# A change to a kernel

A Trainium2 kernel in raw Bass. Each change is traced through the code before it is run; then its result is given, and at the end why.

## The inputs

From the reference program:

~~~python
D_MODEL = 2048
BATCH = 1
SEQ = 512
DEPTH = 2
DEC_BATCH = 1
DEC_SEQ = 64
PAST_LEN = 256
CHUNK = 64
D_MIX = D_MODEL
HEAD_DIM = 128
D_LRU = D_MIX // 2
LRU_BLOCKS = 8
LRU_BLOCK = D_LRU // LRU_BLOCKS
CONV_W = 4
LRU_C = 8.0
D_BAND = D_MIX // 4
N_BAND_HEADS = D_BAND // HEAD_DIM
BAND_PAST_CHUNKS = 8
BAND_PAST = BAND_PAST_CHUNKS * CHUNK
REL_CLIP = 256
D_DSA = D_MIX - D_LRU - D_BAND
N_DSA_HEADS = D_DSA // HEAD_DIM
N_IDX_HEADS = 16
IDX_DIM = 64
TOPK_MAX = 256
Q_BLOCK = 128
ROPE_THETA = 500000.0
ROPE_FRAC = 4
EPS = 1e-6
NEG = -1e30
SPLITS = (D_LRU, D_LRU, D_BAND, D_BAND, D_BAND, D_BAND, D_DSA, D_DSA, D_DSA, D_DSA,
          N_IDX_HEADS * IDX_DIM, IDX_DIM, N_IDX_HEADS)
D_IN = sum(SPLITS)
kernel_name = 'hybrid_streaming_encoder_step'
_drawn_inputs = setup_inputs
def setup_inputs(seed: int = 0) -> dict:
    key = jax.random.key(seed)
    ks = jax.random.split(key, 32)
    f32 = jnp.float32
    def nrm(k, shape, s):
        return jax.random.normal(k, shape, f32) * s
    band_rows = min(BAND_PAST, PAST_LEN)
    return {
        'x_prompt': nrm(ks[0], (BATCH, SEQ, D_MODEL), 1.0),
        'x_sample': nrm(ks[1], (DEC_BATCH, DEC_SEQ, D_MODEL), 1.0),
        'c_prompt': nrm(ks[2], (BATCH, D_MODEL), 1.0),
        'c_sample': nrm(ks[3], (DEC_BATCH, D_MODEL), 1.0),
        'state_conv': nrm(ks[4], (DEPTH, DEC_BATCH, CONV_W - 1, D_LRU), 1.0),
        'state_lru': nrm(ks[5], (DEPTH, DEC_BATCH, D_LRU), 0.5),
        'cache_band_k': nrm(ks[6], (DEPTH, DEC_BATCH, band_rows, N_BAND_HEADS, HEAD_DIM), 1.0),
        'cache_band_v': nrm(ks[7], (DEPTH, DEC_BATCH, band_rows, N_BAND_HEADS, HEAD_DIM), 1.0),
        'cache_dsa_k': nrm(ks[8], (DEPTH, DEC_BATCH, PAST_LEN, N_DSA_HEADS, HEAD_DIM), 1.0),
        'cache_dsa_v': nrm(ks[9], (DEPTH, DEC_BATCH, PAST_LEN, N_DSA_HEADS, HEAD_DIM), 1.0),
        'cache_dsa_idx_k': nrm(ks[10], (DEPTH, DEC_BATCH, PAST_LEN, IDX_DIM), 1.0),
        'g_norm': 1.0 + nrm(ks[11], (DEPTH, D_MODEL), 0.02),
        'w_ada': nrm(ks[12], (DEPTH, D_MODEL, 3 * D_MODEL), 0.5 * D_MODEL ** -0.5),
        'b_ada': nrm(ks[13], (DEPTH, 3 * D_MODEL), 0.02),
        'w_in': nrm(ks[14], (DEPTH, D_MODEL, D_IN), D_MODEL ** -0.5),
        'conv_w': nrm(ks[15], (DEPTH, CONV_W, D_LRU), CONV_W ** -0.5),
        'conv_b': nrm(ks[16], (DEPTH, D_LRU), 0.02),
        'w_rg': nrm(ks[17], (DEPTH, LRU_BLOCKS, LRU_BLOCK, LRU_BLOCK), LRU_BLOCK ** -0.5),
        'b_rg': nrm(ks[18], (DEPTH, D_LRU), 0.02),
        'w_ig': nrm(ks[19], (DEPTH, LRU_BLOCKS, LRU_BLOCK, LRU_BLOCK), LRU_BLOCK ** -0.5),
        'b_ig': nrm(ks[20], (DEPTH, D_LRU), 0.02),
        'lru_lambda': jax.random.uniform(ks[21], (DEPTH, D_LRU), f32, 4.3, 9.0),
        'rel_bias': nrm(ks[22], (DEPTH, N_BAND_HEADS, 2 * REL_CLIP + 1), 0.5),
        'g_branch': 1.0 + nrm(ks[23], (DEPTH, D_MIX), 0.02),
        'w_out': nrm(ks[24], (DEPTH, D_MIX, D_MODEL), D_MIX ** -0.5),
        'g_final': 1.0 + nrm(ks[25], (D_MODEL,), 0.02),
    }
def setup_inputs(seed=0):
    import zlib
    import numpy as np
    out = dict(_drawn_inputs(seed))
    spreads = {}
    factors = {'b_rg': 8.0, 'b_ig': 7.882, 'g_branch': 6.601, 'g_final': 2.725}
    for name, (base, spread) in spreads.items():
        noise = np.random.default_rng([zlib.crc32(name.encode()), seed]).standard_normal(out[name].shape)
        drawn = base * np.exp(spread * noise) if base else spread * noise
        out[name] = __import__('jax').numpy.asarray(drawn.astype(out[name].dtype))
    for name, factor in factors.items():
        out[name] = (out[name] * factor).astype(out[name].dtype)
    return out
~~~

## The kernel

This version passes the check below. Parts that the changes do not touch are left out, as marked.

~~~python
from contextlib import ExitStack
import concourse.bass as bass
import numpy as np
from concourse import mybir
F32 = mybir.dt.float32
F32R = mybir.dt.float32r
BF16 = mybir.dt.bfloat16
ALU = mybir.AluOpType
ACT = mybir.ActivationFunctionType
AX = mybir.AxisListType
P = 128
D_MODEL, SEQ, DEC, PAST, DEPTH = 2048, 512, 64, 256, 2
KT = D_MODEL // P
T = SEQ + DEC
HALF = T // 2
# ... lines 16 to 18 left out
CHUNK, CONV_W, EPS, NEG, TAKEN = 64, 4, 1e-6, -1e30, -3e38
# ... lines 20 to 24 left out
QI = 1
LRU = QI + 8
HEAD = LRU + 2 * G
OUT = HEAD + 8 * 4
# ... lines 29 to 49 left out
NS = PAST + DEC
# ... lines 51 to 53 left out
ACC = {1: 0, 2: 256, 3: 640, 4: 1152}
SEL = {0: 0, 1: 128, 2: 384, 3: 768, 4: 1280}
NK = {0: 128, 1: 256, 2: 384, 3: 512, 4: NS}
# ... lines 57 to 61 left out
def build(nc, inp, out, scratch):
    with ExitStack() as ctx:
# ... lines 64 to 84 left out
        acc = sb("acc", [P, 1472])
# ... lines 86 to 88 left out
        top8 = sb("top8", [P, 3, 8])
# ... lines 90 to 94 left out
        ident = sb("ident", [P, P])
# ... lines 96 to 99 left out
        vec2_of = [sb(f"vec2_{n}", [P, 48]) for n in range(DEPTH)]
# ... lines 101 to 135 left out
        vrow_of = [v[:, 0:2 * P].rearrange("p (a n) -> p a n", a=2) for v in (acc, qi_raw)]
# ... lines 137 to 156 left out
        misc = ctx.enter_context(nc.psum_tensor("misc", [P, 4, 512], F32))
        s_ps = [misc[:, 0, :], misc[:, 1, :]]
        t_ps = misc[:, 2, :]
        o_ps = misc[:, 3, :]
# ... lines 161 to 165 left out
        xt_read = sem("xt_read")
# ... lines 167 to 174 left out
        sel_ready = sem("sel_ready")
# ... lines 176 to 201 left out
        evac = sem("evac")
# ... lines 203 to 213 left out
        t_read = sem("t_read", 1)
# ... lines 215 to 238 left out
        rel_out = sem("rel_out")
# ... lines 240 to 246 left out
        def hold(eng, s, value):
            eng.wait_ge(s, value + start[s.name])
            if not isinstance(value, int):
                eng.sem_inc(ticks, 1)
# ... lines 251 to 265 left out
        def key_cols(b):
            return slice(0, NK[b]) if b < 4 else slice(SEQ, KEYS)
        PARTS = ((0, SEQ, 0), (SEQ, T, 1))
        T_EV = 3 + 8 * 8 + 4
# ... lines 270 to 275 left out
        def _(sp):
            for s, n in started:
                sp.sem_inc(s, n)
            for dst, src in (
                (ident[:, :], inp["ident"]),
                (c_row[0:KT], inp["c_prompt"].rearrange("a (r p) -> (a r) p", p=P)),
                (c_row[KT:2 * KT], inp["c_sample"].rearrange("a (r p) -> (a r) p", p=P)),
            ):
                sp.dma_start(dst, src).then_inc(c_in, 16)
            sp.dma_start(ones[:, :], inp["ones"]).then_inc(ones_in, 16)
            for i in range(10):
                b, slot, cols = i % 5, i % 5, slice(i // 5 * XC, (i // 5 + 1) * XC)
                if i >= 5:
                    sp.wait_ge(xt_read, 2 * (i - 4))
                src = inp["x_prompt"][0, b * P:(b + 1) * P, cols] if b < 4 else inp["x_sample"][0][:, cols]
                sp.dma_start(x_row[slot][0:src.shape[0], :], src).then_inc(x_in[slot], 16)
            for dst, src in (
                (swap_i[:, :], inp["swap_i"]), (swap_d[:, :], inp["swap_d"]),
                (lbf[0:8, 0:384], inp["rel_bias"].rearrange("l h n -> (l h) n")[:, REL - P + 1:]),
            ):
                sp.dma_start(dst, src).then_inc(const_in, 16)
            def load_front(l, n):
# ... lines 298 to 300 left out
                sp.dma_start(raw[:, n % RING, :, 0:w], inp["w_in"][l].rearrange("(k p) n -> p k n", p=P)
                             [:, c * KC:(c + 1) * KC, col:col + w]).then_inc(raw_in[n % RING], 16)
            w_ada = inp["w_ada"][0].rearrange("(k p) n -> p k n", p=P)
            for j in range(HALF_ROWS):
                col = (j // 2 + j % 2 * (KT // KC)) * AB
                for s in range(4):
                    if j > 0:
# ... lines 308 to 316 stand in the diff
                w = inp["w_ada"][layer].rearrange("(k p) n -> p k n", p=P)
                n = LATE_AT[l] + i
                if i == 0:
# ... lines 320 to 325 left out
            for l in range(DEPTH):
                w_in = inp["w_in"][l].rearrange("(k p) n -> p k n", p=P)
                w_out = inp["w_out"][l].rearrange("(k p) n -> p k n", p=P)
                def load(w, t, col, width=P, cs=range(4)):
                    for c in cs:
                        hold(sp, lo_ready, chunk_no(l, t, c) + 1 - RING)
                        sp.dma_start(raw[:, c, :, 0:width],
                                     w[:, c * KC:(c + 1) * KC, bass.ds(col, width)]).then_inc(raw_in[c], 16)
# ... lines 334 to 338 left out
                sp.dma_start(rope[:, :, :], inp["rope_i"]).then_inc(rope_in, 16)
                sp.dma_start(ci[:, :, :], inp["cache_dsa_idx_k"][l, 0].rearrange("(b p) n -> p b n", p=P))\
# ... lines 341 to 348 left out
                for g in range(G):
                    load(w_in, LRU + 2 * g, COL_XA + g * P, cs=(0, 1))
                    if 5 + 2 * g < LATE[l]:
                        load_late(l, 5 + 2 * g)
                    load(w_in, LRU + 2 * g, COL_XA + g * P, cs=(2, 3))
                    load(w_in, LRU + 1 + 2 * g, COL_ZA + g * P, cs=(0, 1))
                    if 6 + 2 * g < LATE[l]:
                        load_late(l, 6 + 2 * g)
                    load(w_in, LRU + 1 + 2 * g, COL_ZA + g * P, cs=(2, 3))
                    hold(sp, gates_made, l * G + g)
                    sp.dma_start(w_rg[:, :], inp["w_rg"][l, g]).then_inc(gate_w_in, 16)
                    sp.dma_start(w_ig[:, :], inp["w_ig"][l, g]).then_inc(gate_w_in, 16)
                def load_head_extras(h, values):
# ... lines 362 to 364 left out
                    else:
                        hold(sp, y_neg, (l * 8 + h) * 5)
                        if h < HEADS:
                            sp.dma_start(bias, scratch["windows"][l * HEADS + h]).then_inc(bias_in, 16)
                    src = inp[f"cache_{kind}_{'v' if values else 'k'}"][l, 0, :, h % HEADS, :]
                    sp.dma_start(cv if values else ck, src.rearrange("(b p) n -> p b n", p=P))\
                        .then_inc(cv_in if values else ck_in, 16)
                for h in range(8):
# ... lines 373 to 378 left out
                    if h == HEADS - 1:
                        sp.dma_start(rope[0:32, :, :], inp["rope_d"]).then_inc(rope_in, 16)
# ... lines 381 to 392 left out
                load(w_out, OUT, 0)
                load_head_extras(7, True)
                load(w_out, OUT + 1, P)
                load(w_out, OUT + 2, 2 * P, cs=(0, 1, 2))
                hold(sp, norm_x, (l + 1) * 2 * KT)
                for s in range(4):
                    sp.dma_start(x_old[s], scratch["x_keep"][l, :, s]).then_inc(old_in[s], 16)
                load(w_out, OUT + 2, 2 * P, cs=(3,))
                load(w_out, OUT + 3, 3 * P)
                with sp.Fori(1, 4) as jj:
                    for s in range(4):
                        hold(sp, x_new, l * KT + 4 * jj + (s - 3))
                        sp.dma_start(x_old[s], scratch["x_keep"][l, :, 4 * jj + s]).then_inc(old_in[s], 16)
                        load(w_out, OUT + s + 4 * jj, jj * 512 + s * P)
            hold(sp, o_made, DEPTH * 40)
            sp.dma_start(g_row, bass.AP(inp["g_final"].tensor, 0, [[0, P], [1, D_MODEL]])).then_inc(g_in, 16)
# ... lines 409 to 422 left out
        def _(pool):
# ... lines 424 to 440 left out
            for l in range(DEPTH):
# ... lines 442 to 446 left out
                with pool.Fori(FRONT, OUT + 1) as t:
                    split(l, t)
                lower(l, KT, 0, G + HEADS)
                split(l, OUT + 1, cs=(0, 1, 2))
                lower(l, KT, G + HEADS, KT)
                split(l, OUT + 1, cs=(3,))
                with pool.Fori(OUT + 2, TILES) as t:
                    split(l, t)
        @block.tensor
        def _(pe):
            pe.wait_ge(c_in, 48)
            pe.wait_ge(psum_clear, 1)
            pe.transpose(proj[0][:, 0, 0:32], c_row, ident[0:32, 0:32]).then_inc(vec_made, 1)
            def turn_x(e):
# ... lines 461 to 464 left out
                if e >= 4:
                    pe.wait_ge(xt_read, e - 3)
                for k in range(4):
                    c = (e % 2 * 4 + k) * P
                    m = pe.transpose(misc[:, e % 4, k * P:k * P + n], x_row[slot][0:n, c:c + P],
                                     ident[0:n, 0:n])
                m.then_inc(xt_made, 1)
            def add_up(k):
                pe.wait_ge(x_squared, k + 1)
                for half in range(2):
                    m = pe.matmul(proj[0][:, half, 0:HALF], ones[:, :],
                                  squares[k % 4][:, half * HALF:(half + 1) * HALF],
                                  start=(k == 0), stop=(k == KT - 1))
                m.then_inc(square_used if k < KT - 1 else ss_made, 1)
            for e in range(12):
                turn_x(e)
            pe.wait_ge(ones_in, 16)
            pe.wait_ge(c_ready, 1)
# ... lines 483 to 490 stand in the diff
                                  start=True, stop=True)
                m.then_inc(ss_made, 1)
            def modulate(j, s):
                if s == 0 and j > 0:
                    hold(pe, ada_read, j)
                hold(pe, ada_in[s], (j + 1) * 16)
                for kk in range(KC):
                    m = pe.matmul(o_ps[32 * kk:32 * kk + 2, :], sc[:, s * KC + kk, :],
                                  ada_w[:, s, kk, :], start=(s == 0), stop=(s == 3),
                                  tile_position=(0, 32 * kk), skip_group_check=True)
                m.then_inc(ada_used, 1)
            def turn_modulation(j):
                hold(pe, ada_read, j + 1)
                if j > 1:
                    hold(pe, ada_added, j // 2)
                for i in range(AB // P):
                    m = pe.matmul(t_ps[:, 256 + j * 8 + 2 * i:258 + j * 8 + 2 * i],
# ... lines 508 to 526 stand in the diff
                        if c == 0:
                            pe.wait_ge(bank_free[b], l * USES[b] + use + 1)
                        if acts is not None:
                            pe.wait_ge(h_low_g, (l * 2 * KT + acts + (c + 1) * KC) // 2)
                            pe.wait_ge(h_low_v, (l * 2 * KT + acts + (c + 1) * KC) // 2)
                        pe.wait_ge(lo_ready, chunk_no(l, t, c) + 1 + RING)
                        for kk in range(KC):
                            k = c * KC + kk
                            for half in range(2):
                                cols = slice(half * HALF, (half + 1) * HALF)
                                dst = proj[b][0:width, half, 0:HALF]
                                pe.matmul(dst, w_hi[:, c, kk, 0:width], act_hi[:, k, cols],
                                          start=(k == 0), stop=False)
                                pe.matmul(dst, w_hi[:, c, kk, 0:width], act_lo[:, k, cols],
                                          start=False, stop=False)
                            for half in range(2):
                                cols = slice(half * HALF, (half + 1) * HALF)
                                m = pe.matmul(proj[b][0:width, half, 0:HALF], w_lo[:, c, kk, 0:width],
                                              act_hi[:, k, cols], start=False, stop=(k == KT - 1))
                        m.then_inc(chunks_used, 1)
                def quarter(n, kk):
                    c, t = n // FRONT, n % FRONT
                    k, at, w = c * KC + kk, n % RING, front_width(n)
                    if t == 0:
                        pe.wait_ge(h_low_g, l * KT + k // 2 + 1)
                        if k > 0:
                            pe.wait_ge(h_low_v, l * KT + (k + 1) // 2)
                    if n < 2:
                        pe.wait_ge(bank_free[1 - n], l * USES[1 - n] + 1)
                    if n == 2 and l > 0:
                        hold(pe, r_ready, l * 5)
                    if kk == 0:
                        pe.wait_ge(lo_ready, l * CHUNKS + n + 1 + RING)
                    for half in range(2):
                        cols = slice(half * HALF, (half + 1) * HALF)
                        dst = front[t][0:w, half, 0:HALF]
                        pe.matmul(dst, w_hi[:, at, kk, 0:w], act_hi[:, k, cols], start=(k == 0), stop=False)
                        pe.matmul(dst, w_hi[:, at, kk, 0:w], act_lo[:, k, cols], start=False, stop=False)
                    for half in range(2):
                        cols = slice(half * HALF, (half + 1) * HALF)
                        m = pe.matmul(front[t][0:w, half, 0:HALF], w_lo[:, at, kk, 0:w], act_hi[:, k, cols],
                                      start=False, stop=(k == KT - 1))
                    if kk == KC - 1:
                        m.then_inc(chunks_used, 1)
                def late_unit(i, u, b):
                    n = LATE_AT[l] + i
                    hold(pe, late_in[u], 16 * (n + 1))
                    for r in range(2):
                        for half in range(2):
                            for kk in range(KC):
                                k = r * KC + kk
                                m = pe.matmul(proj[b][32 * kk:32 * kk + 2, half, A_ROW:A_ROW + P],
                                              sc[:, u * 8 + k, :], late_w[:, u, k, half * P:(half + 1) * P],
                                              start=False, stop=(u == 1 and r == 1),
                                              tile_position=(0, 32 * kk), skip_group_check=True)
# ... lines 582 to 596 left out
                def swap(t_evac, b, perm, src, n, keys=False):
                    hold(pe, evac, l * OUT + t_evac + 1)
                    parts = ((0, 0, 0, HALF), (1, 0, HALF, T)) if not keys else \
                        ((0, 0, 0, HALF), (1, 0, HALF, SEQ), (1, SEQ - HALF, NEW_K, KEYS))
                    for half, at_, a, z in parts:
# ... lines 602 to 604 left out
                def t_event(e):
                    hold(pe, t_read, l * T_EV + e)
                def score(q, b, first=False):
                    hold(pe, roped, l * 17 + q + 2)
                    for hh in range(2):
                        e = 2 * (b - 1) + hh
                        hold(pe, idx_read, l * 64 + (8 * q + e - 3 if not first or e > 3 else 0))
                        rows = slice(64 * hh, 64 * hh + 64)
                        pe.matmul(idx_ps[e % 4][0:NQ[b], 0:NK[b]], qi_rot[rows, q_cols(b)],
                                  ki_t[rows, key_cols(b)], start=True, stop=True).then_inc(idx_made, 1)
                if l > 0:
                    hold(pe, x_whole, l)
                    hold(pe, bank_free[0], l * USES[0])
                    sum_squares(proj[0], sqx)
# ... lines 619 to 635 stand in the diff
                swap(KI, 1, swap_i[0:64, 0:64], ki_raw, 64)
                hold(pe, ci_in, (l + 1) * 16)
                hold(pe, ada_added, 4)
                t_event(0)
                for b in range(2):
                    m = pe.transpose(t_ps[0:64, b * P:(b + 1) * P], ci[:, b, :], ident[:, :])
                m.then_inc(t_made, 1)
                for kk in range(KC):
                    quarter(11, kk)
# ... lines 645 to 647 left out
                for b in range(5):
                    m = pe.transpose(t_ps[0:NQ[b], b * 80:b * 80 + 80], ki_raw[0:80, q_cols(b)],
                                     ident[0:80, 0:80])
# ... lines 651 to 653 left out
                hold(pe, t_read, l * T_EV + 2)
                hold(pe, evac, l * OUT + QI + 2)
# ... lines 656 to 682 left out
                def gates(g):
# ... lines 684 to 686 left out
                    for n, w in enumerate((w_rg, w_ig)):
# ... lines 688 to 692 left out
                def recurrent_block(g, first=False):
                    if first:
                        chunks(LRU, 1, 4, (0,))
                        score(6, 3)
                        chunks(LRU, 1, 4, (1,))
# ... lines 698 to 701 left out
                        chunks(LRU, 1, 4, (2,))
                        score(7, 1)
                        chunks(LRU, 1, 4, (3,))
                        score(7, 2)
                        chunks(LRU + 1, 0, 5, (0,))
                        score(7, 3)
                        chunks(LRU + 1, 0, 5, (1,))
                        score(7, 4)
                        late(7, 0)
                        chunks(LRU + 1, 0, 5, (2, 3))
# ... lines 712 to 802 left out
                for h in range(9):
                    for s in range(8):
# ... lines 805 to 822 left out
                        elif s == 6:
                            hold(pe, stat_ready, l + 1)
                            pe.transpose(t_ps[0:64, 0:P], stat[:, :, :].rearrange("p a g -> p (a g)"),
                                         ident[:, :]).then_inc(t_made, 1)
# ... lines 827 to 865 left out
        def _(act):
            for l in range(DEPTH):
                for n, (name, row, rows) in enumerate((
# ... lines 869 to 873 left out
                )):
                    src = inp[name][l]
# ... lines 876 to 878 left out
                    act.dma_start(vrow_of[l][row:row + rows, int(n > 6), :], src).then_inc(vec_in, 16)
# ... lines 880 to 894 left out
            for k in range(KT):
                if k % 8 == 0:
                    act.wait_ge(xt_read, 10 * (k // 8 + 1))
                hold(act, square_used, k - 3 if k > 3 else 0)
                act.activation(squares[k % 4], xy[:, k, :], ACT.Square).then_inc(x_squared, 1)
            def keep_first(c):
                act.dma_start(scratch["x_keep"][0][:, c * KC:(c + 1) * KC], xy[:, c * KC:(c + 1) * KC, :])\
# ... lines 902 to 904 left out
            act.dma_start(scratch["rows"], lbf[0:8, 0:640]).then_inc(rel_out, 16)
            for l in range(DEPTH):
# ... lines 907 to 926 left out
                def take(t, b, pairs, free):
                    for dst, src in pairs:
                        act.activation(dst, src, ACT.Copy)
                    act.drain().then_inc(evac, 1)
                    if free:
                        act.drain().then_inc(bank_free[b], 1)
                def t_take(e, pairs):
                    hold(act, t_made, l * T_EV + e + 1)
                    for dst, src in pairs:
                        act.activation(dst, src, ACT.Copy)
                    act.drain().then_inc(t_read, 1)
                for c in range(5):
# ... lines 939 to 941 left out
                        keep_first(c)
                    for n in FRONT_CHUNKS[c]:
                        upper_front(n)
# ... lines 945 to 958 stand in the diff
                upper(QI + 2, (0,))
                t_take(0, [(ki_t[64 * n:64 * n + 64, SEQ:NEW_K], t_ps[0:64, 0:2 * P]) for n in range(2)])
                upper(QI + 2, (1,))
# ... lines 962 to 971 left out
                t_take(1, [(kw_tok[:, 0:4, :], t_ps[:, 0:320].rearrange("p (b n) -> p b n", b=4)),
                           (kw_tok[0:DEC, 4, :], t_ps[0:DEC, 320:400])])
                act.dma_start(out["p_dsa_idx_k"][l, 0].rearrange("(b p) n -> p b n", p=P),
# ... lines 975 to 981 stand in the diff
                    take(QI + q, b, [(halves(qi_raw[:, :]), wide(proj[b]))], False)
                def relus(q, b, first=False):
                    for hh in range(2):
# ... lines 985 to 987 left out
                        act.activation(relu[e % 4][0:NQ[b], 0:NK[b]], idx_ps[e % 4][0:NQ[b], 0:NK[b]],
# ... lines 989 to 1017 left out
                def take_input(g):
                    tile_made(act, l, LRU + 2 * g)
                    hold(act, conv_ready, l * G + g)
                    hold(act, pad_ready, l + 1)
                    take(LRU, 1, [(lb[0][:, 3:3 + HALF], proj[1][:, 0, 0:HALF]),
                                  (lb[0][:, 3 + HALF:3 + SEQ], proj[1][:, 1, 0:SEQ - HALF]),
                                  (lb[0][:, S0 + 3:S0 + 3 + DEC], proj[1][:, 1, SEQ - HALF:HALF])], True)
                def take_gate_path(t, b, n):
# ... lines 1026 to 1028 left out
                    act.drain().then_inc(evac, 1)
                def gates(g):
                    hold(act, gates_made, l * G + g + 1)
                    hold(act, sq_used, l * SQ_U + g)
                    for n in range(2):
                        act.activation(lb[2 + n][:, 0:W].rearrange("p (a n) -> p a n", a=2),
                                       misc[:, 2 * n:2 * n + 2, 0:WH], ACT.Tanh, scale=0.5,
                                       bias=hb[:, n, bass.ds(g, 1)])
                    act.drain().then_inc(gates_read, 1)
                    act.activation(lb[4][:, 0:W], lb[2][:, 0:W], ACT.Tanh,
                                   scale=sp_[:, 4, bass.ds(g, 1)], bias=sp_[:, 4, bass.ds(g, 1)])
                    act.activation(lb[5][:, 0:W], lb[2][:, 0:W], ACT.Exp,
                                   scale=sp_[:, 5, bass.ds(g, 1)], bias=sp_[:, 5, bass.ds(g, 1)])
# ... lines 1042 to 1050 left out
                def recurrent_block(g, first=False):
                    if first:
                        upper(LRU + 1, (0,))
                        relus(6, 3)
                        upper(LRU + 1, (1,))
                        relus(6, 4)
                        upper(LRU + 1, (2,))
                        relus(7, 1)
                        upper(LRU + 1, (3,))
                        take_input(0)
                        relus(7, 2)
                        upper(LRU + 2, (0,))
                        relus(7, 3)
# ... lines 1064 to 1069 stand in the diff
                        upper(LRU + 1 + 2 * g, (2, 3))
                        take_input(g)
                        upper(LRU + 2 + 2 * g, (0, 1))
                        square_states(g - 1)
                        upper(LRU + 2 + 2 * g, (2, 3))
                    take_gate_path(LRU + 1 + 2 * g, 0, g)
# ... lines 1076 to 1078 left out
                def head_side(h, s):
                    q, k = q_t[h % 2], k_t[h % 2]
                    kind = "band" if h < HEADS else "dsa"
                    def exp(b):
                        hold(act, y_neg, l * 40 + 5 * h + b + 1)
                        x = s_sb[b % 2][0:NQ[b], 0:NK[b]]
# ... lines 1085 to 1087 left out
                    def take_turned(b, e):
                        hold(act, o_made, l * 40 + 5 * h + max(b - 1, 0))
                        if b < 4:
                            t_take(t_no(h, e), [(p_t[b % 2][:, 0:NK[b]], t_ps[:, 0:NK[b]])])
                        else:
                            t_take(t_no(h, e), [
                                (p_t[0][:, 0:2 * P].rearrange("p (b n) -> p b n", b=2)[:, :, 0:DEC],
                                 t_ps[:, 0:2 * P].rearrange("p (b n) -> p b n", b=2)[:, :, 0:DEC]),
                                (p_t[0][0:DEC, 2 * P:2 * P + DEC], t_ps[0:DEC, 2 * P:2 * P + DEC])])
                    def give(name, dst, tile):
                        act.dma_start(dst, tile).then_inc(tok_out, 16)
                    if s == 0:
                        hold(act, tok_out, l * TOK + 64 * h)
                        t_take(t_no(h, 0), [(k_tok[:, 0:4, :], t_ps.rearrange("p (b n) -> p b n", b=4))])
# ... lines 1102 to 1105 left out
                    elif s == 1:
                        t_take(t_no(h, 1), [(v_tok[:, 0:4, :], t_ps.rearrange("p (b n) -> p b n", b=4))])
# ... lines 1108 to 1115 left out
                    elif s == 4:
                        t_take(t_no(h, 4), [(k_tok[0:DEC, 4, :], t_ps[0:DEC, 0:P]),
                                        (v_tok[0:DEC, 4, :], t_ps[0:DEC, P:2 * P]),
                                        (k[:, SEQ:NEW_K], t_ps[:, 2 * P:4 * P])])
# ... lines 1120 to 1126 left out
                    elif s == 7:
# ... lines 1128 to 1130 left out
                        act.activation(sq[:, 0:SEQ], o_ps[:, 0:SEQ], ACT.Square).then_inc(o_read_a, 1)
                        if h == 7:
                            act.drain().then_inc(sq_made, 1)
                    elif s == 8:
                        hold(act, o_read_v, l * 16 + 2 * h + 2)
                        act.activation(sq[:, SEQ:T], o_ps[:, 0:DEC], ACT.Square)
                        act.drain().then_inc(o_read_a, 1)
                        act.drain().then_inc(sq_made, 1)
                def take_head(h, part):
# ... lines 1140 to 1145 left out
                    if part == 2 and h > 0:
                        hold(act, t_made, l * T_EV + t_no(h - 1, 4) + 1)
# ... lines 1148 to 1160 left out
                for h in range(9):
                    for s in range(8):
# ... lines 1163 to 1177 left out
                        elif s == 6:
                            hold(act, stat_out, l * 64)
                            t_take(2, [(stat_r[:, :], t_ps[0:64, 0:P])])
                            for n, name in enumerate(("p_conv", "p_lru", "s_conv", "s_lru")):
                                rows = slice((0, 24, 32, 56)[n], (24, 32, 56, 64)[n])
# ... lines 1183 to 1185 left out
                                act.dma_start(dst, stat_r[rows, :]).then_inc(stat_out, 16)
# ... lines 1187 to 1191 left out
                        if h == 8 and 2 <= s < 5:
                            upper(OUT + 1, (s - 2,))
# ... lines 1194 to 1201 left out
                upper(OUT + 1, (3,), more=3)
                def out_tile(j, last=False, first=False):
                    if not last and not first:
                        upper(OUT + 1 + j, range(4))
                    square(l * SQ_U + KT + 1 + j, xy[:, j, :] if isinstance(j, int)
                           else xy[:, bass.ds(j, 1), :].rearrange("p a n -> p (a n)"),
                           x_new, l * KT + j + 1)
                    act.dma_start(scratch["x_keep"][l + 1, :, j], xy[:, j, :] if isinstance(j, int)
                                  else xy[:, bass.ds(j, 1), :].rearrange("p a n -> p (a n)"))\
# ... lines 1211 to 1220 left out
        def _(dve):
# ... lines 1222 to 1228 left out
            dve.memset(selm[0:CHUNK, CHUNK:P], NEG)
# ... lines 1230 to 1241 left out
            for e in range(20):
                b, k4 = e // 2 % 5, e // 10 * 2 + e % 2
                n = P if b < 4 else DEC
                dve.wait_ge(xt_made, e + 1)
# ... lines 1246 to 1253 stand in the diff
                dve.tensor_tensor(sel[:, :], sel[:, :], ident[:, a:a + 2], ALU.add)
            dve.drain().then_inc(sel_ready, 1)
            dve.wait_ge(const_in, CONSTS * 16)
# ... lines 1257 to 1271 left out
            def read_rows(j):
                hold(dve, ada_used, 4 * j + 4)
                if j > 1:
                    hold(dve, ada_turned, j - 1)
                dve.tensor_copy(ada_row[j % 2], o_ps).then_inc(ada_read, 1)
            def vectors(l):
                vec1, vec2, sp_ = vec1_of[l], vec2_of[l], sp_of[l]
# ... lines 1279 to 1300 left out
                dve.drain()
                tt(p_, p_, m_, ALU.add)
                dve.drain()
# ... lines 1304 to 1313 stand in the diff
                for a in range(2):
                    tt(mod[:, j0:j1, a], src[:, :, a], vec1[:, j0:j1], ALU.add)
            def scale_up(mod, vec1, j0, j1):
                for a in range(2):
# ... lines 1318 to 1324 stand in the diff
                add_bias(mod, vec1, j0, j1, made[:, 2 * j0:2 * j0 + KC, :])
                add_bias(mod, vec1, KT + j0, KT + j1, made[:, 2 * j0 + KC:2 * j1, :])
                dve.drain().then_inc(ada_added, 1)
                scale_up(mod, vec1, KT + j0, KT + j1)
                dve.drain()
            for l in range(DEPTH):
                mod, vec1, vec2, hg = mod_of[l], vec1_of[l], vec2_of[l], hg_of[l]
# ... lines 1332 to 1338 left out
                hold(dve, r_ready, l * 5 + 1)
                if l == 0:
                    for c in range(4):
# ... lines 1342 to 1353 stand in the diff
                            vectors(c - 1)
                else:
                    for k in range(KT):
# ... lines 1357 to 1368 left out
                def late_take(i, b):
                    n = LATE_AT[l] + i
                    if i < LATE[l]:
                        hold(dve, late_used, 2 * n + 2)
                        dve.tensor_copy(late_row[n % 2].rearrange("p (a n) -> p a n", a=2),
                                        proj[b][:, :, A_ROW:A_ROW + P])
                    if i > 0:
                        hold(dve, late_turned, n)
                        src = proj[b][:, 0, A_MOD:A_MOD + 4].rearrange("p (j a) -> p j a", a=2)
                        if i <= AT:
                            add_bias(mod, vec1, 2 * KT + 2 * (i - 1), 2 * KT + 2 * i, src)
                        else:
                            add_bias(mod_of[1], vec1_of[1], 2 * (i - 1 - AT), 2 * (i - AT), src)
                    dve.drain().then_inc(late_read, 1)
# ... lines 1383 to 1387 left out
                dve.memset(acc[:, :], 0.0)
                def rotate(n, raw_parts, rot, b):
                    hold(dve, swapped, l * 17 + n + 1)
                    rows = rot.shape[0]
                    tt(halves(rot), wide(proj[b])[0:rows], halves(rope[0:rows, 1, :]), ALU.mult)
                    dve.drain().then_inc(bank_free[b], 1)
                    for x, a, z in raw_parts:
                        tt(x, x, rope[0:rows, 0, a:z], ALU.mult)
# ... lines 1396 to 1400 left out
                def take_rows(q, b):
                    hold(dve, evac, l * OUT + QI + q + 1)
                    late_take(q - 2, b)
                def query(q, b, first=False):
                    if not first:
                        hold(dve, idx_made, l * 64 + 8 * q)
                    rotate(q + 1, [(qi_raw[:, :], 0, T)], qi_rot[:, :], b)
                    tt(qi_rot[:, :], qi_rot[:, :], qi_raw[:, :], ALU.add)
                    dve.drain().then_inc(roped, 1)
                def add_scores(q, b):
                    for hh in range(2):
                        e = 2 * (b - 1) + hh
                        hold(dve, idx_read, l * 64 + 8 * q + e + 1)
                        a = acc[0:NQ[b], ACC[b]:ACC[b] + NK[b]]
                        stt(a, relu[e % 4][0:NQ[b], 0:NK[b]],
                            kw_tok[0:NQ[b], b, bass.ds(IDX_DIM + 2 * q + hh, 1)], a, ALU.mult, ALU.add)\
# ... lines 1417 to 1455 stand in the diff
                    state = vec2[:, V2["state_conv"]:V2["state_conv"] + 3 * G]\
                        .rearrange("p (j g) -> p j g", g=G)
                    dve.tensor_copy(lb[0][:, S0:S0 + 3], state[:, :, bass.ds(g, 1)]
                                    .rearrange("p j a -> p (j a)"))
                    hold(dve, evac, l * OUT + LRU + 2 * g + 1)
                    dve.drain()
                    x, y = lb[0], conv_y[g % 2][:, 0:W]
                    dve.tensor_copy(stat[:, 0:3, bass.ds(g, 1)].rearrange("p j a -> p (j a)"),
                                    x[:, SEQ:SEQ + 3])
                    dve.tensor_copy(stat[:, 4:7, bass.ds(g, 1)].rearrange("p j a -> p (j a)"),
                                    x[:, S0 + DEC:S0 + DEC + 3])
                    dve.tensor_scalar(y, x[:, 0:W], col(vec1, V1["conv_w"], g), col(vec1, V1["conv_b"], g),
                                      ALU.mult, ALU.add)
                    for j in range(1, CONV_W):
# ... lines 1470 to 1475 stand in the diff
                    dve.drain().then_inc(bank_free[b], 1)
                    dve.drain().then_inc(zs_ready, 1)
                def tile(v, j):
                    if isinstance(j, int):
                        return v[:, j, :]
                    return v[:, bass.ds(j, 1), :].rearrange("p a n -> p (a n)")
                def recur(g):
# ... lines 1483 to 1496 left out
                    dve.tensor_copy(stat[:, 3, bass.ds(g, 1)], t[:, SEQ - 1:SEQ])
                    dve.tensor_copy(stat[:, 7, bass.ds(g, 1)], t[:, S0 + DEC - 1:S0 + DEC])
# ... lines 1499 to 1503 left out
                def recurrent_block(g, first=False):
                    for _ in range(2):
                        best((1, 2, 3), P)
                    if g == 1:
                        hold(dve, idx_made, (l + 1) * 64)
# ... lines 1509 to 1516 stand in the diff
                        late_take(7 + 2 * g, 0)
                recurrent_block(0, True)
                for g in range(1, G):
                    recurrent_block(g)
                def head_side(h, s):
                    def logits(b):
                        turned = t_no(h - 1, 7) if b < 2 else t_no(h, {2: 2, 3: 3, 4: 5}[b])
                        hold(dve, t_made, l * T_EV + turned + 1)
                        hold(dve, s_made, l * 40 + 5 * h + b + 1)
                        if h >= HEADS:
                            mask = selm[0:NQ[b], SEL[b]:SEL[b] + NK[b]]
                        elif b < 4:
                            mask = bias[:, 0:NK[b]][:, ::-1]
                        else:
                            mask = bias[0:DEC, CHUNK:CHUNK + NS][:, ::-1]
                        x = s_sb[b % 2][0:NQ[b], 0:NK[b]]
                        stt(x, s_ps[b % 2][0:NQ[b], 0:NK[b]], -SCALE, mask, ALU.mult, ALU.subtract)
# ... lines 1534 to 1536 left out
                    def normalise(b):
# ... lines 1538 to 1541 left out
                        x = s_sb[b % 2][0:NQ[b], 0:NK[b]]
# ... lines 1543 to 1555 left out
                    elif s in (7, 8):
# ... lines 1557 to 1559 left out
                        stt(y, o_ps[:, 0:z - a], hg[:, G + h:G + h + 1], y, ALU.mult, ALU.mult)
# ... lines 1561 to 1576 left out
                for h in range(9):
                    for s in range(8):
                        t = HEAD + 4 * h + s // 2
                        if h == 0 and s == 1:
                            if LATE[l] > AT:
                                hold(dve, evac, l * OUT + HEAD + 1)
                                late_take(LATE[l] - 2, t % 2)
                            recur(G - 1)
                            dve.drain().then_inc(stat_ready, 1)
                        if h == 0 and s == 3:
                            if LATE[l] > AT:
                                hold(dve, evac, l * OUT + HEAD + 2)
                                late_take(LATE[l] - 1, t % 2)
                            for _ in range(TOPK_S // 8):
                                best((4,), DEC)
                            for b in (1, 2, 3, 4):
                                dve.tensor_scalar(selm[0:NQ[b], SEL[b]:SEL[b] + NK[b]],
                                                  acc[0:NQ[b], ACC[b]:ACC[b] + NK[b]],
                                                  0.5 * TAKEN, NEG, ALU.is_gt, ALU.mult)
                            dve.drain()
                        if h == 6 and s < 4:
                            hold(dve, t_made, l * T_EV + t_no(5, s))
# ... lines 1599 to 1601 left out
                            dve.drain().then_inc(t_read, 1)
# ... lines 1603 to 1605 left out
                        if HEADS <= h < 8 and s in (2, 4):
                            part = s // 2 - 1
                            x = (q_t if part == 0 else k_t)[h % 2][0:32]
                            parts = [(x, 0, T)] if part == 0 else \
# ... lines 1610 to 1720 left out
def kernel(**inputs):
# ... lines 1722 to 1733 left out
    scratch = {
        "rows": nc.dram_tensor("rel_rows", (8, 640), F32, kind="Internal").ap(),
        "windows": nc.dram_tensor("rel_windows", (8, P, 512), F32, kind="Internal").ap(),
        "x_keep": nc.dram_tensor("x_keep", (DEPTH + 1, P, KT, T), F32, kind="Internal").ap(),
# ... lines 1738 to 1741 left out
~~~

## The check

Each version is built for the chip and then run in the instruction-level simulator with its race detector on. The run must end, and the outputs must be finite and agree with the reference within bounds. A version can fail by a data race, a semaphore race, a deadlock, NaN or inf, wrong values, a read of memory that it has not written, or a refusal by the build. The simulator fills memory that was never written with NaN and refuses most reads of bytes that still belong to an earlier tile. The race detector takes semaphore waits and drains, with what follows from them, as order. Queue order serves between TensorE's matmuls and transposes, except in the row-tile case below; on another engine it does not order a compute instruction's write after an earlier compute instruction's read, whatever the distance. It also counts as data races, when nothing orders them, two engines on one PSUM bank and 32-partition quadrant, reads included; two matmuls from different row tiles of one tiling mode into one bank and quadrant; and two Pool instructions in which different Q7 cores both read or both write the same 16 partitions, the cores being counted from each operand's start partition. A wait on an engine's compute instruction covers its earlier compute instructions. Most reads of SBUF or PSUM bytes last written under another tensor's name are refused, padding included.

## Change 1, to the kernel above

~~~diff
--- before.py
+++ after.py
@@ -308,9 +308,9 @@
                         hold(sp, ada_used, 4 * j + s - 3)
                     sp.dma_start(ada_w[:, s], w_ada[:, s * KC:(s + 1) * KC, col:col + AB])\
                         .then_inc(ada_in[s], 16)
-                if j == 1:
+                if j == 2:
                     sp.wait_ge(xt_read, 20)
-                for n in ((), (0, 1, 2, 3), (4, 5, 6, 7), (), (), (8, 9), (), (10, 11))[j]:
+                for n in ((), (), (0, 1, 2, 3), (4, 5, 6, 7), (), (8, 9), (), (10, 11))[j]:
                     load_front(0, n)
             def load_late(l, i):
                 layer, col = (l, 2 * D_MODEL + AW * i) if i < AT else (l + 1, AW * (i - AT))
@@ -483,8 +483,7 @@
             for e in range(12, 20):
                 turn_x(e)
                 add_up(e - 12)
-            for k in range(8, KT):
-                add_up(k)
+            pe.wait_ge(xt_read, 20)
             def sum_squares(ps, src):
                 for half in range(2):
                     m = pe.matmul(ps[:, half, 0:HALF], ones[:, :], src[:, half * HALF:(half + 1) * HALF],
@@ -508,19 +507,23 @@
                                   ada_row[j % 2][:, i * P:(i + 1) * P],
                                   sel[:, :], start=True, stop=True)
                 m.then_inc(ada_turned, 1)
-            pe.wait_ge(xt_read, 20)
-            pe.wait_ge(sel_ready, 1)
+            for s in range(4):
+                add_up(2 * s + 8)
+                add_up(2 * s + 9)
+                modulate(0, s)
             hold(pe, vec_in, DEPTH * 160)
             for n in range(DEPTH):
                 pe.transpose(t_ps[:, n * P:(n + 1) * P], vrow_of[n][:, 0, :], ident[:, :])
-                m = pe.transpose(o_ps[:, 48 * n:48 * n + 48], vrow_of[n][0:48, 1, :], ident[0:48, 0:48])
+                m = pe.transpose(t_ps[:, 320 + 48 * n:368 + 48 * n], vrow_of[n][0:48, 1, :], ident[0:48, 0:48])
             m.then_inc(vec_made, 1)
+            for s in range(4):
+                modulate(1, s)
+            pe.wait_ge(sel_ready, 1)
             hold(pe, vec_ready, 1)
-            for j in range(2):
-                for s in range(4):
-                    modulate(j, s)
             turn_modulation(0)
             turn_modulation(1)
+            for s in range(4):
+                modulate(2, s)
             for l in range(DEPTH):
                 def chunks(t, b, use, cs, width=P, acts=None):
                     for c in cs:
@@ -619,17 +622,14 @@
                 for c in range(3):
                     parts = [(n, kk) for n in range(FRONT * c, FRONT * c + FRONT) for kk in range(KC)]
                     for i in range(4):
-                        if l == 0:
+                        if l == 0 and i == 2:
+                            turn_modulation(2 * c + 2)
+                            turn_modulation(2 * c + 3)
+                        if l == 0 and (i < 2 or c < 2):
                             for s in (2 * i, 2 * i + 1):
-                                modulate(2 * c + 2 + s // 4, s % 4)
-                        quarter(*parts[2 * i])
-                        quarter(*parts[2 * i + 1])
-                    quarter(*parts[8])
-                    if l == 0:
-                        turn_modulation(2 * c + 2)
-                        turn_modulation(2 * c + 3)
-                    for n, kk in parts[9:]:
-                        quarter(n, kk)
+                                modulate(2 * c + 3 + s // 4, s % 4)
+                        for n, kk in parts[3 * i:3 * i + 3]:
+                            quarter(n, kk)
                 for n in (9, 10):
                     for kk in range(KC):
                         quarter(n, kk)
@@ -945,14 +945,6 @@
                     if l == 0 and c == 0:
                         decay(0)
                         decay(1)
-                        act.wait_ge(rel_out, 16)
-                        act.dma_start(scratch["windows"],
-                                      bass.AP(scratch["rows"].tensor, 0, [[640, 8], [1, P], [1, 512]]))\
-                            .then_inc(rel_out, 16)
-                    if l == 0 and c == 3:
-                        act.wait_ge(rel_out, 32)
-                        act.dma_start(scratch["windows"][:, 0:CHUNK, 0:CHUNK], inp["blocked"])\
-                            .then_inc(rel_out, 16)
                 hold(act, chunks_used, l * CHUNKS + 10)
                 hold(act, tok_out, l * TOK)
                 take(KI, 1, [(halves(ki_raw[0:80, :]), wide(proj[1])[0:80])], False)
@@ -975,7 +967,10 @@
                               kw_tok[:, 0:4, 0:IDX_DIM]).then_inc(ki_out, 16)
                 act.dma_start(out["s_dsa_idx_k"][l, 0], kw_tok[0:DEC, 4, 0:IDX_DIM]).then_inc(ki_out, 16)
                 if l == 0:
-                    act.wait_ge(rel_out, 48)
+                    act.wait_ge(rel_out, 16)
+                    act.dma_start(scratch["windows"],
+                                  bass.AP(scratch["rows"].tensor, 0, [[640, 8], [1, P], [1, 512]]))\
+                        .then_inc(rel_out, 16)
                 def take_query(q, b):
                     tile_made(act, l, QI + q)
                     hold(act, roped, l * 17 + q + 1)
@@ -1064,6 +1059,11 @@
                         upper(LRU + 2, (1,))
                         relus(7, 4)
                         upper(LRU + 2, (2, 3))
+                        if l == 0:
+                            act.wait_ge(rel_out, 32)
+                            act.dma_start(scratch["windows"][:, 0:CHUNK, 0:CHUNK], inp["blocked"])\
+                                .then_inc(rel_out, 16)
+                            act.wait_ge(rel_out, 48)
                     else:
                         upper(LRU + 1 + 2 * g, (0, 1))
                         gates(g - 1)
@@ -1246,8 +1246,6 @@
                 dve.tensor_copy(xy[:, 4 * k4:4 * k4 + 4, b * P:b * P + n],
                                 misc[:, e % 4, :].rearrange("p (k n) -> p k n", k=4)[:, :, 0:n])\
                     .then_inc(xt_read, 1)
-            dve.drain()
-            dve.memset(o_ps, 0.0)
             dve.tensor_tensor(sel[:, :], ident[:, 0:2], ident[:, 32:34], ALU.add)
             for a in (64, 96):
                 dve.drain()
@@ -1304,10 +1302,11 @@
                 dve.tensor_scalar(sp_[:, 4, :], p_, 2.0, None, ALU.mult)
                 dve.tensor_scalar(sp_[:, 5, :], p_, -4.0, None, ALU.mult)
             mean_square(proj[0], r_x, D_MODEL, 1)
+            read_rows(0)
             hold(dve, vec_made, 2)
             for n in range(DEPTH):
                 dve.tensor_copy(vec1_of[n][:, :], t_ps[:, n * P:(n + 1) * P])
-                dve.tensor_copy(vec2_of[n][:, :], o_ps[:, 48 * n:48 * n + 48])
+                dve.tensor_copy(vec2_of[n][:, :], t_ps[:, 320 + 48 * n:368 + 48 * n])
             dve.drain().then_inc(vec_ready, 1)
             made = t_ps[:, 256:256 + 4 * KT].rearrange("p (j a) -> p j a", a=2)
             def add_bias(mod, vec1, j0, j1, src):
@@ -1318,7 +1317,6 @@
                     stt(mod[:, j0:j1, a], mod[:, j0:j1, a], 1.0,
                         vec1[:, V1["g_norm"] + j0 - KT:V1["g_norm"] + j1 - KT], ALU.add, ALU.mult)
             def take_modulation(c):
-                read_rows(2 * c)
                 read_rows(2 * c + 1)
                 mod, vec1, j0, j1 = mod_of[0], vec1_of[0], c * KC, (c + 1) * KC
                 hold(dve, ada_turned, 2 * c + 2)
@@ -1342,12 +1340,15 @@
                         hold(dve, x_first[c], 16)
                         for k in range(c * KC, (c + 1) * KC):
                             tt(xy[:, k, :], xy[:, k, :], r_x, ALU.mult)
+                        dve.drain()
                         take_modulation(c)
                         for k in range(c * KC, (c + 1) * KC):
                             for a, z, w in PARTS:
                                 dve.tensor_scalar(xy[:, k, a:z], xy[:, k, a:z], mod[:, KT + k, w:w + 1],
                                                   mod[:, k, w:w + 1], ALU.mult, ALU.add)
                             dve.drain().then_inc(norm_x, 1)
+                        if c < 3:
+                            read_rows(2 * c + 2)
                         lower(c * KC + 1, 0)
                         lower(c * KC + 3, 0)
                         if c in (1, 2):
@@ -1417,39 +1418,6 @@
                             .then_inc(relu_used, 1)
                         if hh == 0:
                             dve.drain()
-                query(0, 0, True)
-                hold(dve, t_read, l * T_EV + 2)
-                add_scores(0, 1)
-                add_scores(0, 2)
-                query(1, 0)
-                add_scores(0, 3)
-                add_scores(0, 4)
-                add_scores(1, 1)
-                add_scores(1, 2)
-                for q in range(2, 8):
-                    take_rows(q, (q + 1) % 2)
-                    add_scores(q - 1, 3)
-                    add_scores(q - 1, 4)
-                    query(q, (q + 1) % 2)
-                    add_scores(q, 1)
-                    add_scores(q, 2)
-                hold(dve, evac, l * OUT + LRU + 1)
-                late_take(6, 1)
-                add_scores(7, 3)
-                add_scores(7, 4)
-                dve.drain()
-                for b in (1, 2, 3):
-                    end = ACC[b] + NK[b]
-                    dve.memset(acc[0:CHUNK, end - CHUNK:end], NEG)
-                dve.drain()
-                def best(blocks, rows):
-                    for n, b in enumerate(blocks):
-                        dve.max(top8[0:rows, n, :], acc[0:rows, ACC[b]:ACC[b] + NK[b]])
-                    dve.drain()
-                    for n, b in enumerate(blocks):
-                        a = acc[0:rows, ACC[b]:ACC[b] + NK[b]]
-                        dve.match_replace(a, top8[0:rows, n, :], a, TAKEN)
-                    dve.drain()
                 def col(v, base, g):
                     return v[:, bass.ds(base + g, 1)]
                 def convolve(g):
@@ -1470,6 +1438,40 @@
                         dve.drain()
                         stt(y, x[:, j:j + W], col(vec1, V1["conv_w"] + j * G, g), y, ALU.mult, ALU.add)
                     dve.drain().then_inc(conv_ready, 1)
+                query(0, 0, True)
+                hold(dve, t_read, l * T_EV + 2)
+                add_scores(0, 1)
+                add_scores(0, 2)
+                query(1, 0)
+                add_scores(0, 3)
+                add_scores(0, 4)
+                add_scores(1, 1)
+                add_scores(1, 2)
+                for q in range(2, 8):
+                    take_rows(q, (q + 1) % 2)
+                    add_scores(q - 1, 3)
+                    add_scores(q - 1, 4)
+                    query(q, (q + 1) % 2)
+                    add_scores(q, 1)
+                    add_scores(q, 2)
+                hold(dve, evac, l * OUT + LRU + 1)
+                late_take(6, 1)
+                convolve(0)
+                add_scores(7, 3)
+                add_scores(7, 4)
+                dve.drain()
+                for b in (1, 2, 3):
+                    end = ACC[b] + NK[b]
+                    dve.memset(acc[0:CHUNK, end - CHUNK:end], NEG)
+                dve.drain()
+                def best(blocks, rows):
+                    for n, b in enumerate(blocks):
+                        dve.max(top8[0:rows, n, :], acc[0:rows, ACC[b]:ACC[b] + NK[b]])
+                    dve.drain()
+                    for n, b in enumerate(blocks):
+                        a = acc[0:rows, ACC[b]:ACC[b] + NK[b]]
+                        dve.match_replace(a, top8[0:rows, n, :], a, TAKEN)
+                    dve.drain()
                 def gate_path(t, b, dst):
                     hold(dve, evac, l * OUT + t + 1)
                     stt(halves(dst), halves(z_t[:, :]), 1.0, wide(proj[b]), ALU.add, ALU.mult)
@@ -1509,8 +1511,8 @@
                     if 0 < g and 6 + 2 * g <= LATE[l]:
                         hold(dve, evac, l * OUT + LRU + 2 * g + 1)
                         late_take(6 + 2 * g, 1)
-                    convolve(g)
                     if not first:
+                        convolve(g)
                         recur(g - 1)
                     gate_path(LRU + 1 + 2 * g, 0, tile(xy, g))
                     if 7 + 2 * g <= LATE[l]:
~~~

### Trace

Step 1. Hunks in order.
- SP: front chunks 0-3 and the `xt_read` 20 wait move from j=1 to j=2, and 4-7 move to j=3.
- PE prologue: `xt_read` 20 moves up. `add_up(8..15)` interleaves with `modulate(0, s)`. The second vec transposes go to `t_ps[:, 320:416]` instead of `o_ps[:, 0:96]`. `modulate(1)` goes before `sel_ready`/`vec_ready`, and `modulate(2)` after the turns.
- PE front loop: modulates shift by one row, and turns sit at i=2.
- ACT: the windows DMA moves after the ki outputs, and the blocked DMA moves into `recurrent_block(0)`.
- DVE: the `o_ps` memset and its drain go. `read_rows(0)` comes early, and `read_rows(2c+2)` follows the norm of c. A drain is added. `convolve(0)` moves before `add_scores(7, 3)`.

Step 2. SP and `raw`. The first `load_front` is now at j=2, directly after `sp.wait_ge(xt_read, 20)`. The j=1 iteration only fills `ada_w[:, s]` under `hold(sp, ada_used, 4*j+s-3)` = 1..4. The wait still precedes every front load.

Step 3. Does the missing memset expose bad rows? `read_rows` copies all 128 partitions of `o_ps`, but `modulate` writes only rows 32kk and 32kk+1. DVE reads `misc[:, e % 4, :]` for e=3 (b=1, n=128), so four 128-column transposes have filled bank 3 on all partitions. e=15 (b=2) does so again, and e=19 overwrites parts. The bank holds finite x values under the same tensor. `sel` is the sum of identity columns 0, 32, 64 and 96 (and the next ones), so the other rows meet weight 0. Finite times zero adds nothing.

Step 4. `modulate(0, 0)` on bank 3 against DVE's last read: `pe.wait_ge(xt_read, 20)` precedes it. `start=(s == 0)` clears bits per bank and quadrant. The four kk tiles are column tiles in four quadrants, all at row 0. The interleaved `add_up` uses `proj[0]`, a different tensor. `sc`: `c_ready` is waited earlier. `x_squared` and `xt_read` also cover earlier ACT and DVE work, although the writer of `sc` is left out.

Step 5. Columns of `t_ps`: vec1 takes 0:256. Modulation takes 256+8j to 264+8j, with 320 the end at j=7. vec2 takes 320:368 and 368:416. None overlap, and 416 is below 512. DVE reads after `vec_made` 2. PE's next write to bank 2 is `turn_modulation(0)`, behind `hold(pe, vec_ready, 1)`. `modulate(1)` runs meanwhile in bank 3, while DVE reads bank 2.

Step 6. `read_rows(0)` against `modulate(1, 0)`. DVE holds `ada_used` 4, copies, and increments `ada_read` to 1. PE holds `ada_read` 1 before `modulate(1, 0)`. Is there a cycle with `vec_made`? PE increments it before `modulate(1)`, and DVE waits for it after `read_rows(0)`, which needs only `modulate(0)`. None.

Step 7. First trip. `turn_modulation(1)` needs `ada_read` 2, from `read_rows(1)` in `take_modulation(0)` after `ada_used` 8. DVE then holds `ada_turned` 2 and reads `made[0:16 columns]`. `modulate(2, 0)` holds `ada_read` 2. DVE's `read_rows(2)` holds `ada_used` 12 and `ada_turned` 1, giving `ada_read` 3. PE at c=0, i=0 runs `modulate(3, 0)`, which holds 3. At i=2 `turn_modulation(2)` holds `ada_read` 3 and `ada_added` 1, and `turn_modulation(3)` holds `ada_read` 4. That comes from `read_rows(3)`, needing `ada_used` 16, reached at i=1. `modulate(4)` follows.

Step 8. Middle and last trips. At c=1, `modulate(5, 0)` needs `ada_read` 5 from `read_rows(4)` (`ada_used` 20, `ada_turned` 3). The turns of 4 and 5 come at i=2, then `modulate(6)`. At c=2, `modulate(7)` holds `ada_read` 7, supplied by `read_rows(6)` at `ada_used` 28. For i of 2 and 3 the condition is false, so no row 8 exists. `turn_modulation(7)` holds `ada_read` 8, from `read_rows(7)` at `ada_used` 32. Each row runs once, 32 modulates in all. `made` is overwritten only after `ada_added`.

Step 9. Can SP block a row behind front chunks? Row 3 loads before front 4-7. Row 4 loads after them and needs the splits of chunks 0-3; the old order needed those for row 3, with less finished. Row 6 follows front 8-9, needing splits of 4 and 5. Those need at most chunks 0 and 1 used and norm c=2, and `turn_modulation(5)` stands before `modulate(6)`. `FRONT_CHUNKS` itself is left out. No cycle appears in what is printed.

Step 10. Windows. ACT waits 16, issues windows, waits 32, issues blocked, waits 48. Each increment is fully awaited before the next DMA. SP reads `scratch["windows"]` only after all LRU loads, which hold `lo_ready` for chunks that ACT's later `upper` calls feed. Those calls follow the wait for 48. The rows DMA reads `lbf`, and its wait at 16 now follows `take(KI)`. `gates(0)`, the first printed write of `lb[2]` and `lb[3]` on ACT, still follows it. The pad writer behind `pad_ready` is left out.

Step 11. `convolve(0)` early. Its input is ready: `hold(dve, evac, l*OUT + LRU + 1)` stands just before. ACT's `take_input(0)` precedes `relus(7, 2)`, so no wait points back. `relus(7, 3)` needs relu slots freed by `add_scores(7, 1)`, already passed, and `relus(7, 4)` those of `add_scores(7, 2)`, passed too. `recurrent_block` calls `convolve(g)` only if not first, so `conv_ready` counts 8 a layer.

Step 12. Does the earlier `conv_ready` free anything wrongly? Formerly it followed `idx_read` 64. PE's `gates(0)` writes all four `misc` banks, and `idx_ps` has four entries. A race would arise if `gates(0)` leaned on `conv_ready` alone for `relus(7, 4)`. The holds in `gates` and its place among the chunks are left out. ACT's `upper(LRU + 2, (2, 3))` follows `relus(7, 4)`, so a `lo_ready` wait on chunk 2 of that tile would cover it. `conv_y`'s address is likewise unseen. This stays open.

Step 13. Added `dve.drain()` and `read_rows(2c+2)` on DVE: `ada_row[0]` is rewritten only after `ada_turned` j-1, which covers PE's read of it.

Step 14. Weighing. No printed line yields a fault. The riskiest new access with its closing line visible is `modulate(0, 0)` into unzeroed bank 3, closed by `pe.wait_ge(xt_read, 20)` and by `sel`'s zeros. The remaining doubt is the early `conv_ready` in step 12 and the `lb[0]` pads, which would show as a data race. The forecast is a pass.

Verdict before the run: it passes the check (chance of passing: 64 in 100).

### Result

The version passed the check. It also gave the right result on a Trainium2 chip.

## Why change 1 passed

A near version failed with a data race:

~~~text
PsumBankConflict: PSUM bank conflict (core 0): PE WRITE(misc) and the earlier DVE WRITE(misc) both use PSUM bank 7, partitions 0-31, and nothing orders them: the earlier instruction is DVE instruction #32 and engine PE is only synchronized with DVE instructions through #31.
Prior Instruction I-22099 : DVE Memset out=[dt.float32@misc_set+1536:[[2048, 128], [1, 512]]] mode=Const constant=0 
Current Instruction I-2240 :  PE Matmult wait:S[ada_in0]>=16 out=[dt.float32@misc_set+1536:[[2048, 2], [1, 512]]] in=[dt.float32@work_set:[[8192, 128], [1, 512]], dt.float32@sc_set:[[32, 128], [1, 2]]] start_tensor_calc=True stop_tensor_calc=False tile_size=(128, 32) tile_position=(0, 0) 
~~~

From that version to this one:

~~~diff
--- before.py
+++ after.py
@@ -1247,6 +1247,4 @@
                                 misc[:, e % 4, :].rearrange("p (k n) -> p k n", k=4)[:, :, 0:n])\
                     .then_inc(xt_read, 1)
-            dve.drain()
-            dve.memset(o_ps, 0.0)
             dve.tensor_tensor(sel[:, :], ident[:, 0:2], ident[:, 32:34], ALU.add)
             for a in (64, 96):
~~~

The weak point is the first write of `modulate(0, 0)` into `o_ps`, bank 3 of `misc`. In the near version, DVE still ran `dve.memset(o_ps, 0.0)` after its last `xt_read` increment. PE's `pe.wait_ge(xt_read, 20)` covers DVE only up to that last copy. The wait that covered the memset, `pe.wait_ge(sel_ready, 1)`, now stands after `modulate(1, s)`. The message says exactly this: the DVE Memset is instruction #32, PE is synchronized through #31, and the Matmult waits on `ada_in0` at 16, the first modulate. Both write `misc_set+1536`, the bank of `o_ps`.

This version deletes the memset, so DVE's last printed accesses to `misc` before it are the copies counted by `xt_read`, and the moved wait orders them.

Deletion is safe for the values because `read_rows` copies all of `o_ps` and the rows that `modulate` does not write still hold finite transposed x. Transposes of full 128-token blocks filled all partitions and columns of that bank. `sel`, built from `ident`, is zero for those rows, so they add nothing. The vec2 transposes moved to `t_ps[:, 320:416]`, so they do not overwrite the row-0 sums while they stand in `o_ps`.

The trace in hindsight. The forecast was right. Steps 3 and 4 decided it: the bank holds finite data, and `xt_read` 20 orders the first modulate after DVE's last read. Step 4 did not spell out that the removed memset was the access which the relocated `sel_ready` wait had covered. Step 3's bank count holds: e=3, 7, 11, 15 and 19 use bank 3, and the narrow events, those with b=4, are e=8, 9, 18 and 19. They use banks 0, 1, 2 and 3 in that order, so only e=19 is narrow in bank 3. Steps 9, 10 and 12 leaned on left-out lines (`FRONT_CHUNKS`, the pad writer, the holds in `gates`). The pass settles their doubts for the simulator: no race was reported over the early `conv_ready`.

To carry over. When matmuls into a PSUM bank move ahead of a semaphore wait, list every earlier access of another engine to that bank which that wait covered, a clearing memset included. If the memset is deleted instead, check that the unwritten rows were written before with finite data and meet zero weights.
